# A change to a kernel

A Trainium2 kernel in raw Bass. Each change is traced through the code before it is run; then its result is given, and at the end why.

## The inputs

From the reference program:

~~~python
D_MODEL = 1024
BATCH = 1
SEQ = 512
DEPTH = 2
N_GROUPS = 4
GROUP_WIDTH = D_MODEL // N_GROUPS
D_MIX = N_GROUPS * GROUP_WIDTH
HEAD_DIM = 64
CHUNK = 64
EPS = 1e-6
MASK_VALUE = -1e30
MIN_POS = 1e-30
HA = GROUP_WIDTH // HEAD_DIM
DK_A = HEAD_DIM
DV_A = HEAD_DIM
HB = GROUP_WIDTH // HEAD_DIM
DK_B = HEAD_DIM // 2
DV_B = HEAD_DIM
GLA_GATE_RANK = 16
GLA_GATE_NORMALIZER = 16.0
HC = GROUP_WIDTH // HEAD_DIM
MLA_Q_RANK = 256
MLA_KV_RANK = 128
MLA_NOPE = 64
MLA_ROPE = 32
MLA_V = HEAD_DIM
ROPE_THETA = 10000.0
Q_BLOCK = 128
HD = GROUP_WIDTH // HEAD_DIM
DK_D = HEAD_DIM
DV_D = HEAD_DIM
GDN_CONV = 4
D_FF = 2816
FFN_CONV = 3
IN_SPLITS = (
    HA * DK_A, HA * DK_A, HA * DV_A, HA * DV_A,
    HB * DK_B, HB * DK_B, HB * DV_B, GLA_GATE_RANK, HB * DV_B,
    MLA_Q_RANK, MLA_KV_RANK, MLA_ROPE,
    HD * DK_D, HD * DK_D, HD * DV_D, HD, HD, HD * DV_D,
)
D_IN = sum(IN_SPLITS)
N_A_LAYERS = DEPTH // 2
N_B_LAYERS = DEPTH - N_A_LAYERS
MAIN_W = (3 * D_MODEL) // 4
def setup_inputs(seed=0):
    out = dict(first_inputs(seed))
    for name, value in second_inputs(seed + 1).items():
        if name != "x":
            out[name + "_2"] = value
    return out
def setup_inputs(seed=0):
    import zlib
    import numpy as np
    out = dict(_drawn_inputs(seed))
    spreads = {}
    factors = {'mla_q_norm_g': 2.733,
     'mem_2': 2.969,
     'a_norm_2': 8.0,
     'a_q_norm_2': 8.0,
     'a_k_norm_2': 8.0,
     'a_lambda_q1_2': 8.0,
     'a_lambda_k1_2': 6.183,
     'a_lambda_k2_2': 5.481,
     'a_subln_2': 8.0,
     'kv_norm_2': 8.0,
     'b_norm_2': 8.0,
     'mem_norm_2': 8.0,
     'mem_w_kv_2': 2.918,
     'mem_q_norm_2': 8.0,
     'mem_k_norm_2': 8.0}
    for name, (base, spread) in spreads.items():
        noise = np.random.default_rng([zlib.crc32(name.encode()), seed]).standard_normal(out[name].shape)
        drawn = base * np.exp(spread * noise) if base else spread * noise
        out[name] = jnp.asarray(drawn.astype(out[name].dtype))
    for name, factor in factors.items():
        out[name] = (out[name] * factor).astype(out[name].dtype)
    return out
~~~

## The kernel

This version passes the check below. Parts that the changes do not touch are left out, as marked.

~~~python
import numpy as np
import concourse.bass as bass
from concourse import mybir
from contextlib import ExitStack
F32 = mybir.dt.float32
F32R = mybir.dt.float32r
ACT = mybir.ActivationFunctionType
ALU = mybir.AluOpType
AX = mybir.AxisListType
P = 128
S = 512
D = 1024
KD = D // P
TT = S // P
DEPTH = 2
HEAD = 64
CH = 64
NCH = S // CH
LEVELS = (32, 16, 8, 4, 2, 1)
FF = 2816
NFF = FF // P
# ... lines 22 to 24 left out
SLOT_BLOCKS = 16
RING = 4
# ... lines 27 to 29 left out
        self.blocks = []
        self.units = []
        self.first = {}
    def unit(self, name, source, nk, pieces, rows=P, width=1):
# ... lines 34 to 126 left out
def laid_out(plan, sources):
    out = np.zeros((plan.slots, P, SLOT_BLOCKS * P), np.float32)
    for b, block in enumerate(plan.blocks):
        if block is None:
            continue
        name, row0, rows, pieces = block
        w = sources[name]
        for o, c, n in pieces:
            at = (b % SLOT_BLOCKS) * P + o
            out[b // SLOT_BLOCKS, :rows, at:at + n] = w[row0:row0 + rows, c:c + n]
    return out
CONST = {}
# ... lines 139 to 161 left out
    same = lambda n: i // n == j // n
# ... lines 163 to 184 left out
    put("levels", np.tile(np.concatenate(level_masks(), axis=1), (2, 1)))
# ... lines 186 to 246 left out
class Order:
    def __init__(self, eng, sem):
        self.eng, self.sem, self.count = eng, sem, {}
    def __call__(self, ins, sem=None):
        sem = sem or self.sem
# ... lines 252 to 254 left out
    def tell(self, sem):
        self.eng.sem_inc(sem, 1)
        self.count[sem.num] = self.count.get(sem.num, 0) + 1
class Chain:
    def __init__(self, order):
        self.order, self.last = order, None
    def turn(self):
        if self.last:
            self.order.eng.wait_ge(*self.last)
            self.last = None
    def __call__(self, ins, sem=None):
        sem = sem or self.order.sem
# ... lines 267 to 274 left out
class Banks:
    def __init__(self, banks, ready, used):
        self.banks, self.ready, self.used = banks, ready, used
        self.filled = self.taken = 0
    def fill(self, pe):
        n, self.filled = self.filled, self.filled + 1
        if n >= len(self.banks):
            pe.wait_ge(self.used, n - len(self.banks) + 1)
        return self.banks[n % len(self.banks)]
    def full(self, eng, n):
        eng.wait_ge(self.ready, n + 1)
        return self.banks[n % len(self.banks)]
    def take(self, eng):
        n, self.taken = self.taken, self.taken + 1
        eng.wait_ge(self.ready, n + 1)
        return self.banks[n % len(self.banks)]
class Chip:
    SIGNALS = ("vec_step act_step pool_step dense_ready dense_used t_ready t_used v_ready v_used o_ready o_used "
               "const_in ones_in x_in x2_in small_in sums_in conv_ready sig_ready sq_ready scale_ready rstd_ready kn_ready "
               "tok_ready y_ready soft_ready log_ready lg_ready cum_ready dcum_ready decay_ready eb_ready lt_in lt_ready "
               "kb_ready kbt_ready nt_ready nf_ready off_ready x16_ready pow_ready inv_ready mid_ready uw_ready "
               "vnew_ready state_ready o_evac gate_ready q_ready kt_ready vt_ready vexp_ready s_ready pair_ready "
               "osum_ready h_ready res_ready conv2_ready gelu_ready up_ready prod_ready sums_ready negm_ready "
               "p_ready w_ready hi_ready lo_ready qw_ready odd_ready part_used x_hi x_lo f_ready ln_ready exp_ready kd_ready xl_ready cut_ready pt_ready rope_ready tab_ready stored mem_ready d_ready wx_ready").split()
    def __init__(self, nc, ctx):
# ... lines 300 to 317 left out
        self.banks = ctx.enter_context(nc.psum_tensor("banks", [P, 8 * 512], F32))
        self.psum = [self.banks[:, 512 * i:512 * (i + 1)] for i in range(8)]
# ... lines 320 to 322 left out
        at, wide = CONST["decay"]
        self.decay_r = nc.alloc_sbuf_tensor_at("decay_r", [P, wide], F32R, offset=bases["const"] + 4 * at)[:, :]
# ... lines 325 to 330 left out
    def t(self, i, n=1):
        return self.arena[:, i * S:(i + n) * S]
# ... lines 333 to 336 left out
    def t_r(self, i):
        return self.arena_r[i]
    def c(self, name):
        o, w = CONST[name]
        return self.const[:, o:o + w]
    def s(self, name, i=0, n=1):
        o, _ = SMALL[name] if name in SMALL else SMALL2[name]
        return self.small[:, o + i:o + i + n]
    def start(self):
        self.dense = Banks(self.psum[0:2], self.sem("dense_ready"), self.sem("dense_used"))
# ... lines 347 to 354 stand in the diff
        numbers = [s.num for s in self.flags.values()]
        self.nc.gpsimd.sem_clear(range(min(numbers), max(numbers) + 1))
        if also:
            numbers = [s.num for s in also]
            self.nc.gpsimd.sem_clear(range(min(numbers), max(numbers) + 1))
        self.nc.all_engine_barrier()
class Stream:
    def __init__(self, chip, plan, slot_of):
        self.chip, self.plan, self.slot_of = chip, plan, slot_of
        self.free_after = {i + RING: plan.last_unit_of(i) for i in range(plan.slots - RING)}
    def block(self, b, n=1):
        at = (b // SLOT_BLOCKS % RING * SLOT_BLOCKS + b % SLOT_BLOCKS) * P
        return self.chip.ring[:, at:at + n * P]
    def load(self, sp, i):
        at = i % RING * SLOT_BLOCKS * P
        sp.dma_start(self.chip.ring[:, at:at + SLOT_BLOCKS * P], self.slot_of(i)).then_inc(self.chip.w_loaded[i % RING], 16)
# ... lines 371 to 375 left out
    def next_loads(self, sp, split):
        for b in range(RING):
            last = max(i for i in range(self.plan.slots) if i % RING == b)
            sp.wait_ge(self.chip.sem("lo_ready"), split.last_chunk(last) + 1)
            at = b * SLOT_BLOCKS * P
            sp.dma_start(self.chip.ring[:, at:at + SLOT_BLOCKS * P], self.slot_of(self.plan.slots + b)).then_inc(
# ... lines 382 to 402 left out
class Split:
    def __init__(self, chip, stream, u0, u1, tiles, before=0):
        self.chip, self.stream, self.tiles, self.before = chip, stream, tiles, before
# ... lines 406 to 429 left out
    def scalar(self, act, u):
        for c in self.until(self.hi_made, u):
# ... lines 432 to 437 left out
            act.activation(hi, self.stream.block(b, n), ACT.Copy).then_inc(self.chip.sem("hi_ready"), 1)
# ... lines 439 to 458 left out
def hi_part(chip, act, k, src, hi):
    act.activation(hi, src, ACT.Copy).then_inc(chip.sem("x_hi"), 1)
# ... lines 461 to 463 left out
def split_product(chip, pe, split, u, rhs, each=None):
    _, b0, nk = split.stream.plan.units[u]
    bank = chip.dense.fill(pe)
# ... lines 467 to 474 left out
        ins = pe.matmul(out, w_lo, hi, start=False, stop=k == nk - 1)
# ... lines 476 to 478 left out
def product_steps(chip, pe, stream, u, rhs, m=P, each=None):
    _, b0, nk = stream.plan.units[u]
    bank = chip.dense.fill(pe)
# ... lines 482 to 487 left out
        ins = pe.matmul(bank[0:m, 0:r.shape[1]], stream.block(b0 + k)[0:r.shape[0], 0:m], r, start=k == 0, stop=k == nk - 1)
# ... lines 489 to 495 left out
    bank = chip.dense.take(act)
    for i, (func, scale, dst, rows) in enumerate(ops):
        ins = act.activation(dst, bank[rows, :], func, scale=scale)
# ... lines 499 to 502 left out
        self.chip, self.stream, self.u0, self.u1, self.evac, self.rhs = chip, stream, u0, u1, evac, rhs
# ... lines 504 to 511 left out
    def tensor(self, pe, n=99, blocks=None):
        self.walk = self.walk or self.steps(pe)
        if blocks:
            for _ in range(blocks):
                next(self.walk, None)
            return
        goal = min(self.made + n, self.u1)
        while self.made < goal:
            if next(self.walk, None) is None:
                return
# ... lines 522 to 525 left out
ALL = slice(0, P)
# ... lines 527 to 531 left out
    act.activation(sq[i % 2][:, 0:src.shape[1]], src, ACT.Square).then_inc(chip.sem("sq_ready"), 1)
def norm_sum(chip, pe, i, sq, width=S):
    if i and i % KD == 0:
        pe.wait_ge(chip.sem("rstd_ready"), i // KD)
    pe.wait_ge(chip.sem("sq_ready"), i + 1)
    pe.matmul(chip.psum[NORM_BANK][:, 0:width], chip.c("ones"), sq[i % len(sq)][:, 0:width], start=i % KD == 0,
              stop=i % KD == KD - 1).then_inc(chip.sem("sums_ready"), 1)
def norm_rstd(chip, act, order, n, r, count=KD, size=D, width=S):
# ... lines 540 to 542 left out
def rstd(chip, act, order, dst, bank, size, done, bias="eps"):
    order(act.activation(dst, bank, ACT.Ln, bias=chip.c(bias)[0:dst.shape[0]], scale=1.0 / size), chip.sem("t_used"))
    order(act.activation(dst, dst, ACT.Exp, scale=-0.5), done)
X_RSTD = 43
MISC, DR, DC, DZ, DZS = 0, 1, 7, 13, 15
# ... lines 548 to 551 left out
def input_stage(chip, stream, small_dram):
# ... lines 553 to 561 left out
    with nc.Block() as block:
# ... lines 563 to 577 left out
        def _(vec):
            v = Order(vec, chip.sem("vec_step"))
            vec.wait_ge(chip.sem("small_in"), 16)
            free = Chain(v)
# ... lines 582 to 602 left out
def delta_stage(chip, stream):
# ... lines 604 to 615 left out
    meanwhile = Meanwhile(chip, stream, u0, u1, evac, chip.h)
# ... lines 617 to 619 left out
    TOKEN = lambda i: chip.t(i, 2).rearrange("p (t h d) -> p t h d", t=TT, h=4)
    K_TOK, V_TOK, KB = TOKEN(n), TOKEN(n + 2), TOKEN(n + 4)
    kbT = [chip.t(n + 6), chip.t(n + 7)]
    four = lambda i: chip.t(i).rearrange("p (o d) -> p o d", o=4)
    one = Tiles(four(n + 9 + i) for i in range(9))
    two = Tiles([four(DR + i) for i in range(4)] + [chip.o(i).rearrange("p (o d) -> p o d", o=4) for i in range(5)])
    SETS = (one, two)
    AT = [four(n + 18 + t) for t in range(TT)]
    UW = [chip.t(n + 22 + t) for t in range(TT)]
    STATE = chip.t(n + 26)[:, 0:256].rearrange("p (t v) -> p t v", t=2)
# ... lines 630 to 643 left out
    with nc.Block() as block:
# ... lines 645 to 648 left out
        def _(pe):
            meanwhile.tensor(pe, 3)
            for i in range(4):
                pe.wait_ge(chip.sem("sq_ready"), i + 1)
# ... lines 653 to 656 left out
            ins.then_inc(chip.sem("t_ready"), 1)
# ... lines 658 to 667 left out
                ins.then_inc(chip.sem("t_ready"), 1)
# ... lines 669 to 674 left out
                ins.then_inc(chip.sem("t_ready"), 1)
# ... lines 676 to 680 left out
                ins.then_inc(chip.sem("t_ready"), 1)
# ... lines 682 to 685 left out
                ins.then_inc(chip.sem("v_ready"), 1)
# ... lines 687 to 694 left out
            for p in range(TT // 2):
                pair = list(enumerate(SETS))
                for i, w in pair:
                    t = 2 * p + i
                    at = slice(t * P, (t + 1) * P)
                    for rhs in (kbT, cv):
                        for hp in range(2):
                            bank = chip.V.fill(pe)
                            for ht in range(2):
                                rows = slice(64 * hp, 64 * hp + 64)
                                ins = pe.matmul(bank[:, ht * P:(ht + 1) * P], cv[2 + ht][rows, at], rhs[ht][rows, at], start=True, stop=True)
                            ins.then_inc(chip.sem("v_ready"), 1)
# ... lines 707 to 711 left out
                    ins.then_inc(chip.sem("t_ready"), 1)
# ... lines 713 to 750 left out
                    ins.then_inc(chip.sem("t_ready"), 1)
            obank = [chip.O.fill(pe), chip.O.fill(pe)]
            for c in range(S // CH):
                t, rows = c // 2, slice(64 * (c % 2), 64 * (c % 2) + 64)
# ... lines 755 to 757 left out
                pe.wait_ge(chip.sem("state_ready"), c + 1)
# ... lines 759 to 762 left out
                ins.then_inc(chip.sem("v_ready"), 1)
# ... lines 764 to 773 left out
                    ins.then_inc(chip.sem("v_ready"), 1)
# ... lines 775 to 786 left out
        def _(act):
# ... lines 788 to 797 left out
            a(act.activation(TINY[:, 0:32], bank[:, 0:32], ACT.Copy), chip.sem("t_used"))
# ... lines 799 to 807 left out
            a(act.activation(CUMS, bank[:, 0:32], ACT.Copy), chip.sem("t_used"))
# ... lines 809 to 811 left out
            for i in range(4):
                bank = chip.T.take(act)
                dst = (K_TOK, V_TOK)[i // 2][:, :, 2 * (i % 2):2 * (i % 2) + 2, :]
                a(act.activation(dst, bank.rearrange("p (t h d) -> p t h d", t=TT, h=2), ACT.Copy), chip.sem("t_used"))
            a.tell(chip.sem("tok_ready"))
            for ht in range(2):
                a(act.activation(EB[ht], chip.T.take(act), ACT.Exp), chip.sem("t_used"))
            a.tell(chip.sem("eb_ready"))
            for ht in range(2):
                a(act.activation(kbT[ht], chip.T.take(act), ACT.Copy), chip.sem("t_used"))
            a.tell(chip.sem("kbt_ready"))
            def empty(dst, done):
                a(act.activation(dst, chip.T.take(act).rearrange("p (o d) -> p o d", o=4), ACT.Copy), chip.sem("t_used"))
                a.tell(chip.sem(done))
# ... lines 826 to 829 left out
            for p in range(TT // 2):
# ... lines 831 to 841 left out
                for i in range(2):
                    a(act.activation(UW[2 * p + i], chip.T.take(act), ACT.Copy), chip.sem("t_used"))
                    a.tell(chip.sem("uw_ready"))
            meanwhile.scalar(act)
            act.preload_act_table_set(EXP_LN)
            for ht in range(2):
                bank = chip.O.take(act)
                a(act.activation(sq[2 + ht], bank, ACT.Square), chip.sem("o_evac"))
                a(act.activation(kbT[ht], bank, ACT.Copy), chip.sem("o_evac"))
# ... lines 851 to 853 left out
        def _(vec):
            v = Order(vec, chip.sem("vec_step"))
            tt, stt, ts = vec.tensor_tensor, vec.scalar_tensor_tensor, vec.tensor_scalar
            v(vec.memset(chip.t(n + 26)[:, 0:512], 0.0), chip.sem("state_ready"))
# ... lines 858 to 863 left out
            for i in range(6):
                vec.wait_ge(chip.sem("sig_ready"), i + 1)
                v(tt(cv[i], cv[i], raw[i], ALU.mult))
                if i < 4:
                    v(tt(sq[i], cv[i], cv[i], ALU.mult), chip.sem("sq_ready"))
# ... lines 869 to 876 left out
            v(stt(na, y, -1.0, y, ALU.mult, ALU.min), chip.sem("soft_ready"))
            v.tell(chip.sem("kn_ready"))
            v.tell(chip.sem("kn_ready"))
            vec.wait_ge(chip.sem("log_ready"), 1)
            v(stt(y, y, 0.0, na, ALU.max, ALU.add))
            v(stt(by16(lg), by16(y), -1.0, bcast(ea[:, 0:4], TT), ALU.mult, ALU.mult), chip.sem("lg_ready"))
# ... lines 883 to 897 left out
            for t in range(TT):
                bank = chip.V.take(vec)
                for o in range(4):
                    i = 4 * t + head(o)
                    v(ts(AT[t][:, o, :], bank[:, o * P:(o + 1) * P], CUMS[:, i:i + 1], 0.0, ALU.subtract, ALU.min),
                      chip.sem("v_used") if o == 3 else None)
                v.tell(chip.sem("lt_in"))
            for p in range(TT // 2):
                for i, w in enumerate(SETS):
                    t = 2 * p + i
                    vec.wait_ge(chip.sem("lt_ready"), t + 1)
                    for hp in range(2):
                        two = slice(2 * hp, 2 * hp + 2)
                        bank = chip.V.take(vec)[:, 0:256].rearrange("p (o d) -> p o d", o=2)
                        v(tt(w.NT[:, two, :], bank, AT[t][:, two, :], ALU.mult), chip.sem("v_used"))
                    v(tt(w.NT, w.NT, bcast(chip.c("nstrict"), 4), ALU.mult), chip.sem("nt_ready"))
                    for hp in range(2):
                        two = slice(2 * hp, 2 * hp + 2)
                        bank = chip.V.take(vec)[:, 0:256].rearrange("p (o d) -> p o d", o=2)
                        v(tt(AT[t][:, two, :], bank, AT[t][:, two, :], ALU.mult), chip.sem("v_used"))
                for i, w in enumerate(SETS):
# ... lines 919 to 923 left out
                    v(tt(w.X, w.NF, bcast(chip.c("ident"), 4), ALU.add))
                    v(tt(w.XT, w.NT, bcast(chip.c("ident"), 4), ALU.add), chip.sem("x16_ready"))
                def add(dst):
                    bank = chip.V.take(vec).rearrange("p (o d) -> p o d", o=4)
                    v(tt(dst, dst, bank, ALU.add), chip.sem("v_used"))
                    v.tell(chip.sem("inv_ready"))
                for level in range(3):
                    for w in SETS:
                        add(w.X)
                        add(w.XT)
                for w in SETS:
                    add(w.XT)
                    add(w.X)
                for i, w in enumerate(SETS):
                    v(tt(AT[2 * p + i], AT[2 * p + i], bcast(chip.c("tri"), 4), ALU.mult))
                for w in SETS:
                    add(w.XT)
            for c in range(S // CH):
                t, rows = c // 2, slice(64 * (c % 2), 64 * (c % 2) + 64)
                bank = chip.V.take(vec)
                v(tt(VNEW[rows, t, :], UW[t][rows, 0:256], bank[rows, 0:256], ALU.subtract), chip.sem("v_used"))
                v.tell(chip.sem("vnew_ready"))
                if c < S // CH - 1:
                    bank = chip.V.take(vec)
                    for ht in range(2):
                        for hp in range(2):
                            r, at = slice(64 * hp, 64 * hp + 64), slice(64 * hp, 64 * hp + 64)
                            v(stt(STATE[r, ht, at], STATE[r, ht, at], EB[ht][r, c * CH + CH - 1:c * CH + CH],
                                  bank[r, ht * P + 64 * hp:ht * P + 64 * hp + 64], ALU.mult, ALU.add),
                              chip.sem("v_used") if ht + hp == 2 else None)
                    v.tell(chip.sem("state_ready"))
            for ht in range(2):
                vec.wait_ge(chip.sem("rstd_ready"), 5 + ht)
                v(stt(kbT[ht], kbT[ht], chip.s("gdn_g"), rn[ht], ALU.mult, ALU.mult))
                v(tt(chip.o(6 + ht), kbT[ht], z[ht], ALU.mult))
    chip.finish()
def gla_stage(chip, stream, group, names, evac, work):
    nc = chip.nc
    chip.start()
    u0, u1 = stream.units(*names)
    hgrn = group < 2
    nh, dk = (2, 64) if hgrn else (4, 32)
    nj = nh // 2
    n = work
# ... lines 968 to 1004 stand in the diff
            stream.loads(sp, u0, u1)
        @block.tensor
        def _(pe):
            if not hgrn:
# ... lines 1009 to 1033 stand in the diff
                        for part in (LF_HI, LF_LO):
                            for z in range(2):
# ... lines 1036 to 1047 stand in the diff
            for t in range(TT):
                ins = pe.transpose(bank[:, t * P:(t + 1) * P], F1[:, t * P:(t + 1) * P], chip.c("ident"))
            ins.then_inc(chip.sem("t_ready"), 1)
            meanwhile.tensor(pe, blocks=2)
# ... lines 1052 to 1109 stand in the diff
                pe.wait_ge(chip.sem("sq_ready"), j + 1)
                pe.matmul(chip.T.fill(pe), chip.c("blk64"), SQ[j], start=True, stop=True).then_inc(chip.sem("t_ready"), 1)
        @block.scalar
        def _(act):
            a = Order(act, chip.sem("act_step"))
            act.preload_act_table_set(EXP_LN)
            if hgrn:
                act.wait_ge(chip.sem("f_ready"), 2)
                act.activation(F1, F1, ACT.Ln).then_inc(chip.sem("ln_ready"), 1)
                act.activation(F2, F2, ACT.Ln, scale=2.0 ** 60).then_inc(chip.sem("ln_ready"), 1)
            else:
                bank = chip.dense.take(act)
                a(act.activation(F1, bank, ACT.Identity, bias=chip.s("gk_b")), chip.sem("dense_used"))
                a.tell(chip.sem("y_ready"))
                act.wait_ge(chip.sem("soft_ready"), 1)
# ... lines 1125 to 1132 stand in the diff
                for quad in range(2):
                    for z in range(2):
                        bank = chip.T.full(act, first + 2 * quad + z)
                        dst = D[:, lv, 4 * CH * quad:4 * CH * (quad + 1)].rearrange("p l (i z c) -> p l i z c", i=2, z=2)[:, :, :, z, :]
                        act.activation(dst, bank.rearrange("p (i l c) -> p l i c", i=2, l=4), ACT.Exp,
# ... lines 1138 to 1149 stand in the diff
                act.activation(R[j], R[j], ACT.Exp, scale=-0.5).then_inc(chip.sem("rstd_ready"), 1)
        @block.vector
        def _(vec):
            v = Order(vec, chip.sem("vec_step"))
            tt, stt, ts = vec.tensor_tensor, vec.scalar_tensor_tensor, vec.tensor_scalar
            free, cut = Chain(v), Chain(v)
            if hgrn:
                lb, one_less = chip.lbc[:, group:group + 1], chip.lbc[:, 2 + group:3 + group]
                v(ts(f, f, one_less, lb, ALU.mult, ALU.add))
                free(ts(F1, f, 2.0 ** -60, None, ALU.max), chip.sem("f_ready"))
                free(ts(F2, f, 1e-30, 2.0 ** -60, ALU.max, ALU.min), chip.sem("f_ready"))
                free(ts(k, k, one_less, None, ALU.mult))
                free(ts(gate[0], gate[0], chip.s(gain), None, ALU.mult))
                v(stt(q, q, HEAD ** -0.5, sig_q, ALU.mult, ALU.mult), chip.sem("q_ready"))
                vec.wait_ge(chip.sem("ln_ready"), 2)
                v(tt(F1, F1, F2, ALU.add), chip.sem("lg_ready"))
            else:
                v.tell(chip.sem("q_ready"))
                vec.wait_ge(chip.sem("y_ready"), 1)
                v(stt(F2, F1, -1.0, F1, ALU.mult, ALU.min), chip.sem("soft_ready"))
                for j in range(nj):
                    free(stt(gate[j], gate[j], chip.s(gain), sig_g[j], ALU.mult, ALU.mult))
                vec.wait_ge(chip.sem("ln_ready"), 1)
                v(stt(F1, F1, 0.0, F2, ALU.min, ALU.subtract), chip.sem("lg_ready"))
# ... lines 1174 to 1189 stand in the diff
                h = LEVELS[l]
                halves = lambda ap: ap.rearrange("p (b z c) -> p b z c", z=2, c=h)
                x = halves(D[:, l])
                free(tt(x[:, :, 0, :], x[:, :, 0, :], halves(k)[:, :, 0, :], ALU.mult))
# ... lines 1194 to 1230 stand in the diff
    chip.finish()
class Unit:
    def __init__(self, kind, pairs, keys, values, rows, cols, mask=None, first=False, last=False, dst=None, lam=None, scale=1.0):
        self.kind, self.pairs, self.keys, self.values, self.rows, self.cols = kind, pairs, keys, values, rows, cols
        self.mask, self.first, self.last, self.dst, self.lam, self.scale = mask, first, last, dst, lam, scale
class Attention:
    def __init__(self, chip, units, banks, work, stat):
        self.chip, self.units = chip, units
        self.scores = Banks(banks, chip.sem("s_ready"), chip.sem("p_ready"))
        wide = max(len(u.pairs) for u in units)
# ... lines 1241 to 1258 left out
    def tensor(self, pe, meanwhile=None):
        chip, n = self.chip, len(self.units)
        evacs = []
        for i in range(n + self.lag + 2):
            if meanwhile and i % 2 == 0:
                meanwhile.tensor(pe, 1)
            if i < n:
                u = self.units[i]
                for q, k in u.pairs:
                    pe.matmul(self.scores.fill(pe)[:, 0:u.keys], q, k, start=True, stop=True).then_inc(chip.sem("s_ready"), 1)
            if 0 <= i - self.lag - 1 < n:
                u = self.units[i - self.lag - 1]
                pe.wait_ge(chip.sem("w_ready" if u.kind == "soft" else "wx_ready"), self.weights_count[i - self.lag - 1])
                bank = chip.T.fill(pe)
                for b in range(u.keys // P):
                    ins = pe.transpose(bank[:, b * P:(b + 1) * P], self.prob[(i - self.lag - 1) % 4][0][:, b * P:(b + 1) * P], chip.c("ident"))
                ins.then_inc(chip.sem("t_ready"), 1)
                evacs.append(chip.T.filled)
            if 0 <= i - self.lag - 2 < n:
                u = self.units[i - self.lag - 2]
                if u.first:
                    self.obank = chip.O.fill(pe)
                pe.wait_ge(chip.sem("t_used"), evacs[i - self.lag - 2])
                nb = u.keys // P
                for b in range(nb):
                    ins = pe.matmul(self.obank[u.rows, u.cols], u.values(b), self.probT[(i - self.lag - 2) % 2][:, b * P:(b + 1) * P],
                                    start=b == 0, stop=b == nb - 1)
                if u.last:
                    ins.then_inc(chip.sem("o_ready"), 1)
    def scalar(self, act, a, meanwhile=None):
        chip, n = self.chip, len(self.units)
# ... lines 1290 to 1297 left out
        chip, u = self.chip, self.units[i]
# ... lines 1299 to 1313 left out
    def rest_scalar(self, act, c, i):
        chip, n = self.chip, len(self.units)
        if 0 <= i - self.lag - 1 < n:
            u = self.units[i - self.lag - 1]
            c.turn()
            c(act.activation(self.probT[(i - self.lag - 1) % 2][:, 0:u.keys], chip.T.take(act)[:, 0:u.keys], ACT.Copy), chip.sem("t_used"))
# ... lines 1320 to 1327 left out
        if 0 <= i - self.lag - 2 < n and self.units[i - self.lag - 2].last:
            u = self.units[i - self.lag - 2]
            c.turn()
            c(act.activation(u.dst, chip.O.take(act), ACT.Copy), chip.sem("o_used"))
# ... lines 1332 to 1339 left out
    def maxima(self, vec, c, i):
        chip, u = self.chip, self.units[i]
        tt, stt, ts = vec.tensor_tensor, vec.scalar_tensor_tensor, vec.tensor_scalar
        for j in range(len(u.pairs)):
# ... lines 1344 to 1357 left out
            else:
# ... lines 1359 to 1368 left out
                c(stt(l, z, -1.0, z, ALU.mult, ALU.min), chip.sem("negm_ready"))
                yield True
    def weights(self, vec, c, i):
        chip, u, w = self.chip, self.units[i], self.prob[i % 4]
        tt, stt, ts = vec.tensor_tensor, vec.scalar_tensor_tensor, vec.tensor_scalar
# ... lines 1374 to 1376 left out
        if u.kind == "soft":
# ... lines 1378 to 1380 left out
            if len(u.pairs) == 2:
# ... lines 1382 to 1389 left out
                c(stt(p, p, self.col("inv", s), p1, ALU.mult, ALU.subtract), chip.sem("w_ready"))
# ... lines 1391 to 1405 left out
def latent_stage(chip, stream):
# ... lines 1407 to 1410 left out
    PART = [chip.t(48 + k) for k in range(KD)]
    meanwhile = Meanwhile(chip, stream, ub, u1, [[(ACT.Copy, 1.0, part, ALL)] for part in PART], lambda k: chip.o(2 + k))
    cq, ckv, misc = [chip.t(CQ), chip.t(CQ + 1)], chip.t(CKV), chip.t(MISC)
    QH, KH = [chip.t(12 + h) for h in range(4)], [chip.t(16 + h) for h in range(4)]
    V_TOK = chip.t(20, 2).rearrange("p (t h d) -> p t h d", t=TT, h=4)
    SQ, R = [chip.t(22 + i) for i in range(3)], [chip.t(25), chip.t(26)]
# ... lines 1417 to 1419 left out
    for ht in range(2):
        for hp in range(2):
            h = 2 * ht + hp
            for t in range(TT):
                keys = (t + 1) * P
                units.append(Unit("soft", [(QH[h][0:96, t * P:keys], KH[h][0:96, 0:keys])], keys,
                                  (lambda b, h=h: V_TOK[:, b, h, :]), slice(64 * hp, 64 * hp + 64), slice(t * P, keys),
                                  mask=chip.c("causal"), first=hp == 0 and t == 0, last=hp == 1 and t == TT - 1,
                                  dst=chip.o(4 + ht), scale=scale))
    attn = Attention(chip, units, chip.psum[4:6], 29, STAT)
    with nc.Block() as block:
# ... lines 1431 to 1438 left out
                pe.wait_ge(chip.sem("sq_ready"), i + 1)
                ins = pe.matmul(bank, chip.c("ones"), SQ[i], start=i != 1, stop=i > 0)
                if i > 0:
                    ins.then_inc(chip.sem("t_ready"), 1)
# ... lines 1443 to 1466 left out
                act.activation(SQ[i], x, ACT.Square).then_inc(chip.sem("sq_ready"), 1)
# ... lines 1468 to 1489 left out
        def _(vec):
            v = Order(vec, chip.sem("vec_step"))
            tt, stt = vec.tensor_tensor, vec.scalar_tensor_tensor
# ... lines 1493 to 1508 left out
def residual(chip, vec, v, src, gain, r, tmp, done=None):
# ... lines 1510 to 1555 left out
def glu_stage(chip, stream):
# ... lines 1557 to 1561 left out
    gate, conv, up = ([chip.t(2 * NFF + 2 * i), chip.t(2 * NFF + 2 * i + 1)] for i in range(3))
# ... lines 1563 to 1565 left out
    with nc.Block() as block:
# ... lines 1567 to 1619 left out
        def _(vec):
            v = Order(vec, chip.sem("vec_step"))
            stt = vec.scalar_tensor_tensor
            free = Chain(v)
# ... lines 1624 to 1671 left out
def late_project_stage(chip, stream, kind, layer, small_dram, pos_dram, mem_dram, work):
# ... lines 1673 to 1679 left out
    VT = chip.t(LV, 6).rearrange("p (t c) -> p t c", t=TT)
    h_kv, h_b = parts_of_h(chip, kind, "kv"), parts_of_h(chip, kind, "b")
    cut = u1 - 3
    if diff:
        tiles = pairs_of(chip.t_r, LSPLIT, 4)
    else:
        tiles = [(chip.t_r(i), chip.t_r(i + 1)) for i in (LSPLIT + 8, LSIG, work + 3, work + 6)]
# ... lines 1687 to 1695 left out
    operands = [(dst(k), parts(k)) for (_, dst), parts in zip(gains, (h_kv, h_b)) for k in range(KD)]
    name = lambda u: stream.plan.units[u][0]
    with nc.Block() as block:
# ... lines 1699 to 1767 left out
                        act.activation(sq[k % 4], mem(k), ACT.Square).then_inc(chip.sem("sq_ready"), 1)
# ... lines 1769 to 1777 left out
        def _(vec):
            v = Order(vec, chip.sem("vec_step"))
            tt, stt, ts = vec.tensor_tensor, vec.scalar_tensor_tensor, vec.tensor_scalar
# ... lines 1781 to 1814 left out
            free = Chain(v)
            def normalise(i):
                gain, _ = gains[i // KD]
# ... lines 1818 to 1849 left out
def token_major(chip, pe, split, u, h):
    b0, _ = split.stream.plan.units[u][1:]
    banks = [chip.dense.fill(pe), chip.dense.fill(pe)]
# ... lines 1853 to 1865 left out
def empty_values(chip, act, VT, name):
    i, half = int(name[1]), name[-1] == "b"
    bank = chip.dense.take(act).rearrange("p (t c) -> p t c", t=2)
    act.activation(VT[:, 2 * half:2 * half + 2, 256 * i:256 * i + 256], bank, ACT.Copy).then_inc(chip.sem("dense_used"), 1)
def late_prepare_stage(chip, stream, kind, layer, work):
# ... lines 1871 to 1874 left out
    VT = chip.t(LV, 6).rearrange("p (t c) -> p t c", t=TT)
# ... lines 1876 to 1885 left out
        tiles = pairs_of(chip.t_r, LSPLIT, 4)
    else:
        tiles = pairs_of(chip.h_r, 0, 4)
# ... lines 1889 to 1891 left out
    with nc.Block() as block:
# ... lines 1893 to 1905 left out
                    pe.wait_ge(chip.sem("sq_ready"), i + 1)
# ... lines 1907 to 1933 left out
            a(act.activation(sq[0], items[0][0], ACT.Square), chip.sem("sq_ready"))
# ... lines 1935 to 1939 left out
                    a(act.activation(sq[(i + 1) % 2], items[i + 1][0], ACT.Square), chip.sem("sq_ready"))
# ... lines 1941 to 1945 left out
        def _(vec):
            v = Order(vec, chip.sem("vec_step"))
            tt, stt = vec.tensor_tensor, vec.scalar_tensor_tensor
# ... lines 1949 to 1966 left out
                    v(tt(TMP, bank, chip.t(LSIN), ALU.mult), chip.sem("v_used"))
# ... lines 1968 to 1972 left out
def late_attention_stage(chip, kind, layer, work):
    nc = chip.nc
    chip.start()
    VT = chip.t(LV, 6).rearrange("p (t c) -> p t c", t=TT)
# ... lines 1977 to 1979 left out
    if kind == "diff":
        for h in range(6):
            rows = slice(64 * (h % 2), 64 * (h % 2) + 64)
            for t in range(TT):
                keys = (t + 1) * P
                pairs = [(chip.t(LQ + 3 * c + h // 2)[rows, t * P:keys], chip.t(LK + 3 * c + h // 2)[rows, 0:keys]) for c in range(2)]
                units.append(Unit("soft", pairs, keys, (lambda b, h=h: VT[:, b, h * P:(h + 1) * P]), ALL, slice(t * P, keys),
                                  mask=chip.c("causal"), first=t == 0, last=t == TT - 1, dst=chip.h(h),
                                  lam=chip.stat[:, 42:43], scale=HEAD ** -0.5))
    else:
        for h in range(12):
            rows = slice(64 * (h % 2), 64 * (h % 2) + 64)
# ... lines 1992 to 1998 left out
        rows = slice(64 * (h % 2), 64 * (h % 2) + 64)
# ... lines 2000 to 2042 left out
                pe.wait_ge(chip.sem("sq_ready"), h + 1)
# ... lines 2044 to 2061 left out
                act.activation(sq[h], chip.h(h), ACT.Square).then_inc(chip.sem("sq_ready"), 1)
# ... lines 2063 to 2111 left out
def late_layer(chip, kind, layer, small_dram, pos_dram, mem_dram, w_dram, first_slot, out=None):
# ... lines 2113 to 2186 left out
        chip = Chip(nc, ctx)
# ... lines 2188 to 2239 left out
~~~

## The check

Each version is built for the chip and then run in the instruction-level simulator with its race detector on. The run must end, and the outputs must be finite and agree with the reference within bounds. A version can fail by a data race, a semaphore race, a deadlock, NaN or inf, wrong values, a read of memory that it has not written, or a refusal by the build. The simulator fills memory that was never written with NaN and refuses most reads of bytes that still belong to an earlier tile.

## Change 1, to the kernel above

~~~diff
--- before.py
+++ after.py
@@ -347,8 +347,7 @@
         self.T = Banks(self.psum[2:4], self.sem("t_ready"), self.sem("t_used"))
         self.V = Banks(self.psum[4:6], self.sem("v_ready"), self.sem("v_used"))
         self.O = Banks(self.psum[6:8], self.sem("o_ready"), self.sem("o_used"))
-        two = lambda i: self.banks[:, 512 * i:512 * (i + 2)].rearrange("p (b c) -> p b c", b=2)
-        self.G = Banks([two(4), two(6)], self.sem("v_ready"), self.sem("v_used"))
+        self.G = Banks(self.psum[4:8], self.sem("v_ready"), self.sem("v_used"))
     def sem(self, name):
         return self.flags[name]
     def finish(self, also=()):
@@ -968,37 +967,41 @@
     if hgrn:
         q, k, f, sig_q = (chip.t(b + group) for b in (AQ, AK, AF, AQS))
         vT, gate = [chip.t(AI + group)], [chip.t(AG + group)]
-        out, gain, masks = group, "hgrn_g", "hm2"
+        out, gain = group, "hgrn_g"
     else:
         q, k, f = chip.t(BQ), chip.t(BK), chip.t(n)
         vT, gate, sig_g = ([chip.t(b), chip.t(b + 1)] for b in (BV, BG, BGS))
         n += 1
-        out, gain, masks = 2, "gla_g", "hm4"
+        out, gain = 2, "gla_g"
     nl = len(LEVELS)
     D = chip.t(n, nl + 2).rearrange("p (l c) -> p l c", l=nl + 2)
     KD_TOK, F1, F2, STATE = (chip.t(n + nl + 2 + i) for i in range(4))
     LF_HI, LF_LO = chip.t_r(n + nl + 6), chip.t_r(n + nl + 7)
     n += nl + 8
-    QM = [chip.t(n + i) for i in range(nh)]
-    A = [chip.t(n + nh + j).rearrange("p (h c) -> p h c", h=2) for j in range(nj)]
-    n += nh + nj
+    QD = chip.t(n)
+    A = [chip.t(n + 1 + j) for j in range(nj)]
+    n += 1 + nj
     SQ, OG, R = ([chip.t(n + nj * i + j) for j in range(nj)] for i in range(3))
     n += 3 * nj
-    V_TOK = chip.t(n, nj).rearrange("p (t h d) -> p t h d", t=TT, h=nh)
+    V_TOK = [chip.t(n + j) for j in range(nj)]
     assert n + nj <= ARENA
     QE, KE = nl, nl + 1
     EARLY = (4, 5)
     LATE = (0, 1, 2, 3)
     VT, LFT = 0, nj
-    E_EARLY, KDT, E_LATE, UPD = nj + 1, nj + 5, nj + 6, nj + 10
-    NORM = UPD + 2
-    GRAMS = 4
+    E_EARLY, KDT = nj + 1, nj + 5
+    E_LATE = KDT + nj
+    UPD = E_LATE + 4
+    NORM = UPD + 1
+    GRAMS = nl + 1
     OUT = GRAMS * nj
     meanwhile = Meanwhile(chip, stream, u0 if hgrn else u0 + 1, u1, evac, chip.h if hgrn else lambda k: chip.o((0, 1, 6, 7)[k]))
     parity = lambda c: slice(64 * (c % 2), 64 * (c % 2) + 64)
     chunk = lambda c: slice(c * CH, (c + 1) * CH)
-    in_pair = lambda ap, j: ap[j].rearrange("p (t z c) -> p z t c", z=2, c=CH)
-    by_pair = lambda bank: bank[:, :, 0:TT * CH].rearrange("p z (t c) -> p z t c", t=TT)
+    half = lambda h: slice(64 * (h % 2), 64 * (h % 2) + 64)
+    own = lambda h: slice(h * dk, (h + 1) * dk)
+    by_head = lambda j: (2 * j, 2 * j + 1)
+    kd_tok = lambda h, c: KD_TOK[half(h), (h // 2 * NCH + c) * dk:(h // 2 * NCH + c + 1) * dk]
     with nc.Block() as block:
         @block.sync
         def _(sp):
@@ -1009,25 +1012,18 @@
                 product(chip, pe, stream, u0, lambda k: chip.t(MISC)[0:16, :])
             for j in range(nj):
                 bank = chip.T.fill(pe)
-                for t in range(TT):
-                    ins = pe.transpose(bank[:, t * P:(t + 1) * P], vT[j][:, t * P:(t + 1) * P], chip.c("ident"))
+                for c in range(NCH):
+                    for h in range(2):
+                        ins = pe.matmul(bank[half(h), chunk(c)], vT[j][half(h), chunk(c)], chip.c("ident")[half(h), half(h)],
+                                        start=True, stop=True)
                 ins.then_inc(chip.sem("t_ready"), 1)
-            def gram(bank, slot, x, y, j):
-                for t in range(TT):
-                    for h in range(2):
-                        rows = slice((2 * j + h) * dk, (2 * j + h + 1) * dk)
-                        for c in (2 * t, 2 * t + 1):
-                            ins = pe.matmul(bank[parity(c), h, 256 * slot + t * CH:256 * slot + (t + 1) * CH],
-                                            x[rows, chunk(c)], y[rows, chunk(c)], start=True, stop=True)
-                return ins
-            def diagonal(j):
-                gram(chip.G.fill(pe), 0, k, q, j).then_inc(chip.sem("v_ready"), 1)
-            def levels(j, pair):
+            def gram(x, y, j):
                 bank = chip.G.fill(pe)
-                for slot, l in enumerate(pair):
-                    ins = gram(bank, slot, D[:, l], D[:, l], j)
+                for c in range(NCH):
+                    for h in by_head(j):
+                        ins = pe.matmul(bank[half(h), chunk(c)], x[own(h), chunk(c)], y[own(h), chunk(c)], start=True, stop=True)
                 ins.then_inc(chip.sem("v_ready"), 1)
-            def decays(half):
+            def decays(part_of_levels):
                 for quad in range(2):
                     banks = [chip.T.fill(pe), chip.T.fill(pe)]
                     for i in range(2):
@@ -1036,12 +1032,12 @@
                                 c = 4 * quad + 2 * i + z
                                 at = (c // 2) * P
                                 ins = pe.matmul(banks[z][:, 256 * i:256 * (i + 1)], part[parity(c), at:at + P],
-                                                chip.decay_r[parity(c), 256 * half:256 * (half + 1)],
+                                                chip.decay_r[parity(c), 256 * part_of_levels:256 * (part_of_levels + 1)],
                                                 start=i == 0 and part is LF_HI, stop=i == 1 and part is LF_LO, skip_group_check=True)
                                 if i == 1 and part is LF_LO:
                                     ins.then_inc(chip.sem("t_ready"), 1)
             pe.wait_ge(chip.sem("q_ready"), 1)
-            diagonal(0)
+            gram(k, q, 0)
             meanwhile.tensor(pe, blocks=6)
             pe.wait_ge(chip.sem("lg_ready"), 1)
             bank = chip.T.fill(pe)
@@ -1052,58 +1048,53 @@
             pe.wait_ge(chip.sem("t_used"), LFT + 1)
             decays(1)
             meanwhile.tensor(pe, blocks=4)
-            bank = chip.T.fill(pe)
             pe.wait_ge(chip.sem("kd_ready"), 1)
-            for t in range(TT):
-                ins = pe.transpose(bank[:, t * P:(t + 1) * P], D[:, KE, t * P:(t + 1) * P], chip.c("ident"))
-            ins.then_inc(chip.sem("t_ready"), 1)
+            for j in range(nj):
+                bank = chip.T.fill(pe)
+                for c in range(NCH):
+                    for h in by_head(j):
+                        ins = pe.matmul(bank[half(h), c * dk:(c + 1) * dk], D[own(h), KE, chunk(c)], chip.c("ident")[own(h), own(h)],
+                                        start=True, stop=True)
+                ins.then_inc(chip.sem("t_ready"), 1)
             decays(0)
             meanwhile.tensor(pe, blocks=2)
-            pe.wait_ge(chip.sem("xl_ready"), 2)
-            levels(0, EARLY)
-            pe.wait_ge(chip.sem("t_used"), KDT + 1)
-            banks = [chip.T.fill(pe), chip.T.fill(pe)]
-            for t in range(TT):
+            for i, l in enumerate(EARLY):
+                pe.wait_ge(chip.sem("xl_ready"), i + 1)
+                gram(D[:, l], D[:, l], 0)
+            pe.wait_ge(chip.sem("t_used"), KDT + nj)
+            bank = chip.T.fill(pe)
+            for c in range(NCH - 1):
                 for h in range(nh):
-                    for c in (2 * t + 1, 2 * t):
-                        if c < NCH - 1:
-                            ins = pe.matmul(banks[1 - c % 2][h * dk:(h + 1) * dk, t * CH:(t + 1) * CH],
-                                            KD_TOK[parity(c), t * P + h * dk:t * P + (h + 1) * dk], V_TOK[parity(c), t, h, :],
-                                            start=True, stop=True)
-                        if h == nh - 1 and c == NCH - 3:
-                            ins.then_inc(chip.sem("t_ready"), 1)
-                        if h == nh - 1 and c == NCH - 2:
-                            ins.then_inc(chip.sem("t_ready"), 1)
-            meanwhile.tensor(pe, blocks=4)
-            pe.wait_ge(chip.sem("xl_ready"), 4)
-            levels(0, LATE[0:2])
-            meanwhile.tensor(pe, blocks=2)
-            pe.wait_ge(chip.sem("xl_ready"), 6)
-            levels(0, LATE[2:4])
+                    ins = pe.matmul(bank[own(h), chunk(c)], kd_tok(h, c), V_TOK[h // 2][half(h), chunk(c)], start=True, stop=True)
+            ins.then_inc(chip.sem("t_ready"), 1)
+            for i, l in enumerate(LATE):
+                if i % 2 == 0:
+                    meanwhile.tensor(pe, blocks=3)
+                pe.wait_ge(chip.sem("xl_ready"), 2 + i + 1)
+                gram(D[:, l], D[:, l], 0)
             for j in range(1, nj):
-                diagonal(j)
-                for pair in (EARLY, LATE[0:2], LATE[2:4]):
-                    meanwhile.tensor(pe, blocks=2)
-                    levels(j, pair)
+                gram(k, q, j)
+                for i, l in enumerate(EARLY + LATE):
+                    if i % 2 == 0:
+                        meanwhile.tensor(pe, blocks=2)
+                    gram(D[:, l], D[:, l], j)
             if nj == 1:
                 meanwhile.tensor(pe, blocks=4)
             for j in range(nj):
                 bank = chip.G.fill(pe)
-                pe.wait_ge(chip.sem("state_ready"), NCH - 1)
+                if j == 0:
+                    pe.wait_ge(chip.sem("qw_ready"), 1)
+                    pe.wait_ge(chip.sem("state_ready"), NCH - 1)
                 for c in range(NCH):
-                    for h in (2 * j, 2 * j + 1):
-                        v = slice(64 * (h % 2), 64 * (h % 2) + 64)
-                        pe.matmul(bank[v, c % 2, (c // 2) * CH:(c // 2 + 1) * CH], STATE[:, chunk(c)], QM[h][:, chunk(c)],
-                                  start=c < 2, stop=False, skip_group_check=True)
+                    for h in by_head(j):
+                        pe.matmul(bank[half(h), chunk(c)], STATE[own(h), chunk(c)], QD[own(h), chunk(c)],
+                                  start=c == 0, stop=False, skip_group_check=True)
                 meanwhile.tensor(pe, blocks=2)
                 pe.wait_ge(chip.sem("cut_ready"), j + 1)
-                for t in range(TT):
-                    for h in (2 * j, 2 * j + 1):
-                        v = slice(64 * (h % 2), 64 * (h % 2) + 64)
-                        for c in (2 * t, 2 * t + 1):
-                            ins = pe.matmul(bank[v, c % 2, t * CH:(t + 1) * CH], V_TOK[parity(c), t, h, :],
-                                            A[j][parity(c), h % 2, t * CH:(t + 1) * CH], start=False, stop=t == TT - 1,
-                                            skip_group_check=True)
+                for c in range(NCH):
+                    for h in by_head(j):
+                        ins = pe.matmul(bank[half(h), chunk(c)], V_TOK[j][half(h), chunk(c)], A[j][half(h), chunk(c)],
+                                        start=False, stop=c == NCH - 1, skip_group_check=True)
                 ins.then_inc(chip.sem("v_ready"), 1)
             meanwhile.tensor(pe)
             for j in range(nj):
@@ -1125,8 +1116,7 @@
                 a(act.activation(F2, F2, ACT.Exp))
                 act.activation(F2, F2, ACT.Ln, bias=1.0).then_inc(chip.sem("ln_ready"), 1)
             for j in range(nj):
-                bank = chip.T.full(act, VT + j).rearrange("p (t h d) -> p t h d", t=TT, h=2)
-                act.activation(V_TOK[:, :, 2 * j:2 * j + 2, :], bank, ACT.Copy).then_inc(chip.sem("t_used"), 1)
+                act.activation(V_TOK[j], chip.T.full(act, VT + j), ACT.Copy).then_inc(chip.sem("t_used"), 1)
             act.activation(LF_HI, chip.T.full(act, LFT), ACT.Copy).then_inc(chip.sem("hi_ready"), 1)
             def exponentials(first, half):
                 lv = slice(0, 4) if half == 0 else slice(4, 8)
@@ -1138,12 +1128,14 @@
                                        scale=1.0 if hgrn else 1.0 / 16.0).then_inc(chip.sem("t_used"), 1)
             exponentials(E_EARLY, 1)
             meanwhile.scalar(act, 1)
-            act.activation(KD_TOK, chip.T.full(act, KDT), ACT.Copy).then_inc(chip.sem("t_used"), 1)
+            for j in range(nj):
+                act.activation(KD_TOK[:, j * NCH * dk:(j + 1) * NCH * dk], chip.T.full(act, KDT + j)[:, 0:NCH * dk], ACT.Copy).then_inc(
+                    chip.sem("t_used"), 1)
             exponentials(E_LATE, 0)
             meanwhile.scalar(act)
             for j in range(nj):
                 bank = chip.G.full(act, OUT + j)
-                act.activation(in_pair(SQ, j), by_pair(bank), ACT.Square).then_inc(chip.sem("sq_ready"), 1)
+                act.activation(SQ[j], bank, ACT.Square).then_inc(chip.sem("sq_ready"), 1)
             for j in range(nj):
                 act.activation(R[j], chip.T.full(act, NORM + j), ACT.Ln, bias=chip.c("eps"), scale=1.0 / 64.0).then_inc(chip.sem("t_used"), 1)
                 act.wait_ge(chip.sem("t_used"), NORM + j + 1)
@@ -1174,16 +1166,17 @@
             free(vec.memset(STATE[:, 0:CH], 0.0))
             vec.wait_ge(chip.sem("hi_ready"), 1)
             tt(LF_LO, chip.T.full(vec, LFT), LF_HI.bitcast(F32), ALU.subtract).then_inc(chip.sem("t_used"), 1)
-            def select(j, n, slot, l):
-                bank = chip.G.full(vec, GRAMS * j + n)[:, :, 256 * slot:256 * (slot + 1)].rearrange("p h (t c) -> p h t c", t=TT)
-                dst = A[j].rearrange("p h (t c) -> p h t c", t=TT)
-                mask = chip.c("levels")[:, l * CH:(l + 1) * CH].unsqueeze(1).unsqueeze(1).broadcast_to([P, 2, TT, CH])
+            def select(j, n):
+                bank = chip.G.full(vec, GRAMS * j + n).rearrange("p (c i) -> p c i", c=NCH)
+                dst = A[j].rearrange("p (c i) -> p c i", c=NCH)
+                l = (0, *(l + 1 for l in EARLY + LATE))[n]
+                mask = chip.c("levels")[:, l * CH:(l + 1) * CH].unsqueeze(1).broadcast_to([P, NCH, CH])
                 cut.turn()
                 if n == 0:
                     cut(tt(dst, bank, mask, ALU.mult), chip.sem("v_used"))
                 else:
-                    cut(vec.copy_predicated(dst, mask.bitcast(mybir.dt.int32), bank), chip.sem("v_used") if slot else None)
-            select(0, 0, 0, 0)
+                    cut(vec.copy_predicated(dst, mask.bitcast(mybir.dt.int32), bank), chip.sem("v_used"))
+            select(0, 0)
             vec.wait_ge(chip.sem("t_used"), E_EARLY + 4)
             free(tt(D[:, KE], D[:, KE], k, ALU.mult), chip.sem("kd_ready"))
             def weighed(l):
@@ -1194,37 +1187,27 @@
                 free(tt(x[:, :, 1, :], x[:, :, 1, :], halves(q)[:, :, 1, :], ALU.mult), chip.sem("xl_ready"))
             for l in EARLY:
                 weighed(l)
-            for h in range(nh):
-                free(stt(QM[h], q, chip.c(masks)[:, h:h + 1], D[:, QE], ALU.mult, ALU.mult))
+            free(tt(QD, D[:, QE], q, ALU.mult), chip.sem("qw_ready"))
             vec.wait_ge(chip.sem("t_used"), E_LATE + 4)
-            for l in LATE[0:2]:
-                weighed(l)
-            for slot, l in enumerate(EARLY):
-                select(0, 1, slot, l + 1)
-            for l in LATE[2:4]:
-                weighed(l)
-            banks = [chip.T.full(vec, UPD), chip.T.full(vec, UPD + 1)]
+            weighed(LATE[0])
+            weighed(LATE[1])
+            select(0, 1)
+            select(0, 2)
+            weighed(LATE[2])
+            weighed(LATE[3])
+            bank = chip.T.full(vec, UPD)
             for c in range(NCH - 1):
-                at = (c // 2) * CH
                 v(stt(STATE[:, chunk(c + 1)], STATE[:, chunk(c)], D[:, QE, (c + 1) * CH - 1:(c + 1) * CH],
-                      banks[1 - c % 2][:, at:at + CH], ALU.mult, ALU.add), chip.sem("state_ready"))
-                if c >= NCH - 3:
-                    vec.sem_inc(chip.sem("t_used"), 1)
-            for n, pair in ((2, LATE[0:2]), (3, LATE[2:4])):
-                for slot, l in enumerate(pair):
-                    select(0, n, slot, l + 1)
-            cut.turn()
-            v.tell(chip.sem("cut_ready"))
-            for j in range(1, nj):
-                select(j, 0, 0, 0)
-                for n, pair in ((1, EARLY), (2, LATE[0:2]), (3, LATE[2:4])):
-                    for slot, l in enumerate(pair):
-                        select(j, n, slot, l + 1)
+                      bank[:, chunk(c)], ALU.mult, ALU.add), chip.sem("state_ready"))
+            vec.sem_inc(chip.sem("t_used"), 1)
+            for j in range(nj):
+                for n in range(0 if j else 3, GRAMS):
+                    select(j, n)
                 cut.turn()
                 v.tell(chip.sem("cut_ready"))
             for j in range(nj):
                 vec.wait_ge(chip.sem("sq_ready"), j + 1)
-                v(tt(in_pair(OG, j), by_pair(chip.G.full(vec, OUT + j)), in_pair(gate, j), ALU.mult))
+                v(tt(OG[j], chip.G.full(vec, OUT + j), gate[j], ALU.mult))
             for j in range(nj):
                 vec.wait_ge(chip.sem("rstd_ready"), j + 1)
                 v(tt(chip.o(out + j), OG[j], R[j], ALU.mult))
~~~

### Trace

1. The hunks in order.
 - `Chip.start`: `G` goes from two bank pairs to four single banks, `self.psum[4:8]`, with `v_ready`/`v_used` kept.
 - Layout: `QM` (nh tiles) becomes `QD` (one). `A` and `V_TOK` become plain [P, 512] tiles with rows by head. `KDT` spans nj fills, `UPD` one, `GRAMS` is 7. New helpers are `half`, `own`, `by_head`, `kd_tok`.
 - PE: V and KD transposes become small matmuls on identity blocks; one gram per bank; one update bank; output per head; waits on `xl_ready`, `qw_ready`.
 - Scalar: plain copies; nj copies for KD; plain `SQ`.
 - Vector: `select(j, n)`, `QD`, state from one bank, plain `OG`.

2. T fills (banks 2 and 3). With nj=1: VT 0, LFT 1, E_EARLY 2-5, KDT 6, E_LATE 7-10, UPD 11, NORM 12. With nj=2: VT 0-1, LFT 2, 3-6, KDT 7-8, E_LATE 9-12, UPD 13, NORM 14-15. PE fills in that order: V, F1, `decays(1)` with four banks, KD nj times, `decays(0)`, one update, norms. Each fill has one `t_ready` increment; in `decays` it is the `i == 1 and part is LF_LO` matmul of each z. The constants agree.

3. `t_used`. The scalar engine gives nj, then four, nj, four; vector gives LFT and UPD one each. Total before the norms for nj=2: 2+1+4+2+4+1 = 14 = NORM, so `act.wait_ge(chip.sem("t_used"), NORM + j + 1)` is exact. Can scalar and vector increments be confused? PE issues `decays(1)` after `t_used >= LFT + 1`, so no E_EARLY read counts before LFT's. NORM's second fill (15) needs 14, which is UPD's count or norm 0's. Norm 0 follows `cut_ready`, told by vector after `vec.sem_inc(chip.sem("t_used"), 1)`, so UPD comes first. That `sem_inc` is only a sequencer instruction, and the Trainium skill warns that such an increment does not show completion. The body of `Order` is left out. On printed lines the danger is reuse of UPD's bank, and norm 1 sits behind `pe.wait_ge(chip.sem("state_ready"), NCH - 1)`, whose seventh increment rides on the last `stt`. Closed by that wait.

4. G fills. For j=0: n=0 diagonal, 1-2 EARLY, 3-6 LATE. For j=1: 7-13. OUT is 7 (hgrn) or 14-15. `fill(n)` from n=4 waits `v_used >= n - 3`. Each `select` now gives one `v_used`. n=4 needs one, from `select(0, 0)`; n=5 and 6 need `select(0, 1)` and `select(0, 2)`; n=7 needs `select(0, 3)`; n=14 needs 11, which is `select(1, 3)`. `G.full(GRAMS * j + n)` names the same fills. The index tuple gives 0,5,6,1,2,3,4 for n=0..6, matching grams over `EARLY + LATE`, levels 4,5,0,1,2,3.

5. Is there a wait cycle? Vector: `select(0,0)`, KE, EARLY, `QD`, wait E_LATE+4, LATE 0 and 1, selects 1 and 2, LATE 2 and 3, then UPD. PE: grams 1 and 2 need `xl_ready` 1 and 2; the update needs KD copies and T reuse at E_LATE+3; gram 3 needs `xl_ready` 3, gram 4 needs 4, gram 5 needs 5, gram 6 needs 6. UPD is issued before gram 3, so vector's state loop never waits on a gram that waits on it. Scalar reaches KD after `meanwhile.scalar(act, 1)`; the printed block calls before that point (6, 2, 4) are unchanged, and the final `meanwhile.tensor(pe)` still precedes the norms. No cycle appears.

6. Shapes and values. V: lhsT `vT[j][half(h), chunk(c)]` is 64x64 against a 64x64 identity block, giving [time, d]. KD for gla: lhsT [32, 64], identity [32, 32], output 64 partitions by 32 columns. `kd_tok` for h=3, c=7 starts at (8+7)*32 = 480 and ends at 512, and the copy with j=1 writes 256:512. For hgrn, c=7 ends at 512. Update: [64, dk] by [64, 64] lands in `own(h)`, covering 128 partitions in both variants. Chunks 0-6 are written and only those are read.

7. Gram orientation: `x.T @ y` gives [key, query] per chunk. The mask is 64 rows tiled twice, so both halves see it. Output `V_TOK.T @ A` gives [d, query] in `half(h)`. The state term uses `STATE[own(h)]` with `QD[own(h)]`, so the old head masks are not needed. Columns are in natural time order, which is why `gate[j]`, `SQ[j]` and `OG[j]` lose `in_pair`.

8. Accumulation bits. OUT starts with `start=c == 0` per head; h=0 clears quadrants 0-1 and h=1 clears 2-3 of the bank. Chunks 1-7 find clear bits and overwrite; the V_TOK pass adds. Neither head clears the other's bits, because the Trainium skill's PSUM page puts a `first_mm` clear over bank × written quadrants. Grams and updates have one matmul per element, so clearing beside finished data does no harm.

9. Row tiles sharing a bank. Does the single bank now let two row tiles collide? V, grams: input rows of head 0 write partitions 0-63 only, head 1 writes 64-127 only. KD is the same. Update for gla: heads 0,1,2,3 use row tiles 0,64,0,64 and output quadrants 0,1,2,3. The PSUM page quotes AWS forbidding different row tiles in one bank at once, while its measured collision was in one bank × quadrant. These stay in separate quadrants, so only the stricter reading objects.

10. OUT for gla is the less clean case: head 1 writes partitions 64-127 first from rows 32-63, then from rows 64-127; heads 2 and 3 also change row tile. Between the passes stand `meanwhile.tensor(pe, blocks=2)` and the `cut_ready` wait. The dense products overlap all rows where blocks remain, and the TensorE page says matmuls start and complete in program order. The measured collision concerned row tiles of one tiling mode; here the passes have K=32 and K=64. The page does not settle that mix, so a small doubt remains. In hgrn both passes use equal rows.

11. Data hazards. `QD` is written after `t_used >= E_EARLY + 4` and signalled on `qw_ready`, a name in `SIGNALS`; PE waits for it. V_TOK and KD_TOK are covered by `t_used >= KDT + nj`. `copy_predicated` rewrites `A`; `cut.turn()` precedes each one, and `cut.turn()` precedes `cut_ready`. The vector read of OUT follows `sq_ready`, after the scalar read of that bank, so no two engines meet in a bank. The inner `half` parameter of `exponentials` shadows the helper but uses only the number.

12. Space and legality: arena use falls, and `LF_HI`/`LF_LO` keep their indices. Operand starts 0/32/64/96 with K=32, M=64 and K=64, M=32 are legal tile positions.

13. Forecast: counts, layouts and waits agree. The riskiest new access is gla's output bank taking two row tiles in one quadrant, kept apart by in-order matmuls with `meanwhile.tensor(pe, blocks=2)` and the `cut_ready` wait between. A bank conflict is the only remaining candidate; passing is more likely.

Verdict before the run: it passes the check (chance of passing: 77 in 100).

### Result

The version passed the check. It also gave the right result on a Trainium2 chip.

## Why change 1 passed

A near version failed with a data race:

~~~text
PsumBankConflict: PSUM bank conflict (core 0): PE WRITE(banks) and the earlier PE WRITE(banks) both use PSUM bank 3, partitions 0-31, and nothing orders them: the earlier instruction is PE instruction #1338 and engine PE is only synchronized with PE instructions through #1333. PSUM collision: two Tensor Engine matmuls from different row tiles (stationary operands at SBUF partitions 0 and 64, tiling mode 32x64) write the same PSUM bank quadrant (partitions 0-63 and 0-63) without ordering. The PE array runs different row tiles of one tiling mode concurrently; on trn2 this is NRT error 1004 (PSUM_COLLISION) at 4 or more fp32 columns per matmul and silently wrong sums at 1-2 columns.
[cut]
~~~

From that version to this one:

~~~diff
--- before.py
+++ after.py
@@ -990,5 +990,7 @@
     LATE = (0, 1, 2, 3)
     VT, LFT = 0, nj
-    E_EARLY, KDT, E_LATE, UPD = nj + 1, nj + 5, nj + 6, nj + 10
+    E_EARLY, KDT = nj + 1, nj + 5
+    E_LATE = KDT + nj
+    UPD = E_LATE + 4
     NORM = UPD + 1
     GRAMS = nl + 1
@@ -1047,12 +1049,12 @@
             decays(1)
             meanwhile.tensor(pe, blocks=4)
-            bank = chip.T.fill(pe)
             pe.wait_ge(chip.sem("kd_ready"), 1)
-            for c in range(NCH):
-                for h in range(nh):
-                    at = (h // 2 * NCH + c) * dk
-                    ins = pe.matmul(bank[half(h), at:at + dk], D[own(h), KE, chunk(c)], chip.c("ident")[own(h), own(h)],
-                                    start=True, stop=True)
-            ins.then_inc(chip.sem("t_ready"), 1)
+            for j in range(nj):
+                bank = chip.T.fill(pe)
+                for c in range(NCH):
+                    for h in by_head(j):
+                        ins = pe.matmul(bank[half(h), c * dk:(c + 1) * dk], D[own(h), KE, chunk(c)], chip.c("ident")[own(h), own(h)],
+                                        start=True, stop=True)
+                ins.then_inc(chip.sem("t_ready"), 1)
             decays(0)
             meanwhile.tensor(pe, blocks=2)
@@ -1060,5 +1062,5 @@
                 pe.wait_ge(chip.sem("xl_ready"), i + 1)
                 gram(D[:, l], D[:, l], 0)
-            pe.wait_ge(chip.sem("t_used"), KDT + 1)
+            pe.wait_ge(chip.sem("t_used"), KDT + nj)
             bank = chip.T.fill(pe)
             for c in range(NCH - 1):
@@ -1127,5 +1129,7 @@
             exponentials(E_EARLY, 1)
             meanwhile.scalar(act, 1)
-            act.activation(KD_TOK, chip.T.full(act, KDT), ACT.Copy).then_inc(chip.sem("t_used"), 1)
+            for j in range(nj):
+                act.activation(KD_TOK[:, j * NCH * dk:(j + 1) * NCH * dk], chip.T.full(act, KDT + j)[:, 0:NCH * dk], ACT.Copy).then_inc(
+                    chip.sem("t_used"), 1)
             exponentials(E_LATE, 0)
             meanwhile.scalar(act)
~~~

The weakest place was the KD transpose with four heads (`dk` 32). `D[own(h), KE, chunk(c)]` starts at partitions 0, 32, 64, 96, while `bank[half(h), ...]` writes 0-63 for heads 0 and 2, and 64-127 for heads 1 and 3.

The near version put all four heads in one bank. Heads 0 and 2 (likely the pair; the message names no source line) then came from row tiles 0 and 64 in mode 32x64 and wrote partitions 0-63 of one bank, exactly what the message reports. Bank 3 fits: with `nj` 2, `KDT` is 7, and fill 7 of `self.psum[2:4]` is bank 3.

The rule is in the PSUM page and the message: two TensorE writes from different row tiles of one tiling mode must not meet in one bank × quadrant unordered, and queue order does not order them.

Here `for j in range(nj):` takes a fresh `chip.T.fill(pe)`, and `for h in by_head(j)` puts heads 0 and 1 in bank 3, heads 2 and 3 in bank 2. Inside a bank the two row tiles write different quadrants. The grams are likewise one pair of heads to a bank, and in the update each head has its own quadrant, `own(h)`.

The trace in hindsight. The forecast was right. Step 9 decided it: "KD is the same" holds because each bank takes only one pair of heads, though the step does not mention the split over two banks that makes it so.

Step 13 is false in "kept apart by in-order matmuls": the message shows that PE order alone does not separate row tiles of one tiling mode. `cut_ready` does not either; its selects wait on grams issued before the state matmuls. What likely keeps gla's two output passes clean is that their modes differ, K=32 against K=64, and the message's rule covers one mode. The chip result shows no harm there, which settles step 10's doubt for this kernel.

Step 10's "where blocks remain" rested on left-out lines, as did step 3 on `Order`.

To carry over. When heads are packed into one PSUM bank with small matmuls, list for each matmul its operand's start partition and its output quadrants: two different row tiles of one tiling mode in one quadrant of a bank need to be kept apart, for instance by separate banks or quadrants, a wait or an explicit drain, since PE queue order does not keep them apart.
